# A change to a kernel

A Trainium2 kernel in Tile. Each change is traced through the code before it is run; then its result is given, and at the end why.

## The inputs

From the reference program:

~~~python
D_MODEL = 1024
BATCH = 1
SEQ = 1024
DEPTH = 2
EPS = 1e-6
D_FF = 4 * D_MODEL
N_EVEN = (DEPTH + 1) // 2
N_ODD = DEPTH // 2
CHUNK = 128
BLOCK_Q = 128
REL_BUCKETS = 32
REL_MAX_DIST = 128
N_BIAS_HEADS = 8
SSD_D_INNER = D_MODEL
SSD_HEAD_DIM = 64
SSD_HEADS = SSD_D_INNER // SSD_HEAD_DIM
SSD_GROUPS = 4
SSD_STATE = 128
SSD_CONV = 4
SSD_CONV_CH = SSD_D_INNER + 2 * SSD_GROUPS * SSD_STATE
DIFF_HEADS = N_BIAS_HEADS
DIFF_HEAD_DIM = D_MODEL // (2 * DIFF_HEADS)
DIFF_QK = DIFF_HEADS * 2 * DIFF_HEAD_DIM
DIFF_V = DIFF_HEADS * 2 * DIFF_HEAD_DIM
EVEN_SPLITS = (SSD_D_INNER, SSD_CONV_CH, SSD_HEADS, DIFF_QK, DIFF_QK, DIFF_V)
EVEN_IN = sum(EVEN_SPLITS)
EVEN_MIX = SSD_D_INNER + DIFF_V
RET_HEADS = 4
RET_QK_DIM = 128
RET_V_DIM = 256
ROPE_BASE = 10000.0
SWA_HEADS = N_BIAS_HEADS
SWA_KV_HEADS = 2
SWA_HEAD_DIM = 64
WINDOW = 128
ODD_IN = sum(ODD_SPLITS)
ODD_MIX = RET_HEADS * RET_V_DIM + SWA_HEADS * SWA_HEAD_DIM
_drawn_inputs = setup_inputs
def setup_inputs(seed: int = 0) -> dict:
    key = jax.random.key(seed)
    ks = jax.random.split(key, 24)
    def nrm(k, shape, scale):
        return jax.random.normal(k, shape, jnp.float32) * scale
    dt0 = jnp.exp(jax.random.uniform(ks[11], (N_EVEN, SSD_HEADS), jnp.float32,
                                     minval=math.log(1e-3), maxval=math.log(1e-1)))
    return {
        "x": nrm(ks[0], (BATCH, SEQ, D_MODEL), 1.0),
        "c": nrm(ks[1], (BATCH, D_MODEL), 1.0),
        "rel_bias": nrm(ks[2], (REL_BUCKETS, N_BIAS_HEADS), 0.5),
        "norm_gains": 1.0 + nrm(ks[3], (DEPTH, 4, D_MODEL), 0.05),
        "mod_w": nrm(ks[4], (DEPTH, 2, D_MODEL, 3 * D_MODEL), D_MODEL ** -0.5),
        "mod_b": nrm(ks[5], (DEPTH, 2, 3 * D_MODEL), 0.02),
        "mlp_w1": nrm(ks[6], (DEPTH, D_MODEL, D_FF), D_MODEL ** -0.5),
        "mlp_w2": nrm(ks[7], (DEPTH, D_FF, D_MODEL), D_FF ** -0.5),
        "e_w_in": nrm(ks[8], (N_EVEN, D_MODEL, EVEN_IN), D_MODEL ** -0.5),
        "e_conv_w": nrm(ks[9], (N_EVEN, SSD_CONV, SSD_CONV_CH), SSD_CONV ** -0.5),
        "e_conv_b": nrm(ks[10], (N_EVEN, SSD_CONV_CH), 0.02),
        "e_dt_bias": dt0 + jnp.log(-jnp.expm1(-dt0)),
        "e_A_log": jnp.log(jax.random.uniform(ks[12], (N_EVEN, SSD_HEADS), jnp.float32, minval=1.0, maxval=16.0)),
        "e_D": 1.0 + nrm(ks[13], (N_EVEN, SSD_HEADS), 0.05),
        "e_ssd_norm": 1.0 + nrm(ks[14], (N_EVEN, SSD_D_INNER), 0.05),
        "e_lambda": nrm(ks[15], (N_EVEN, 4, DIFF_HEAD_DIM), 0.1),
        "e_diff_norm": 1.0 + nrm(ks[16], (N_EVEN, 2 * DIFF_HEAD_DIM), 0.05),
        "e_w_out": nrm(ks[17], (N_EVEN, EVEN_MIX, D_MODEL), EVEN_MIX ** -0.5),
        "o_w_in": nrm(ks[18], (N_ODD, D_MODEL, ODD_IN), D_MODEL ** -0.5),
        "o_sinks": nrm(ks[19], (N_ODD, SWA_HEADS), 0.5),
        "o_w_out": nrm(ks[20], (N_ODD, ODD_MIX, D_MODEL), ODD_MIX ** -0.5),
    }
def setup_inputs(seed=0):
    import zlib
    import numpy as np
    out = dict(_drawn_inputs(seed))
    spreads = {}
    factors = {'e_conv_b': 5.84, 'e_D': 8.0, 'o_sinks': 8.0}
    for name, (base, spread) in spreads.items():
        noise = np.random.default_rng([zlib.crc32(name.encode()), seed]).standard_normal(out[name].shape)
        drawn = base * np.exp(spread * noise) if base else spread * noise
        out[name] = jnp.asarray(drawn.astype(out[name].dtype))
    for name, factor in factors.items():
        out[name] = (out[name] * factor).astype(out[name].dtype)
    return out
~~~

## The kernel

This version passes the check below. Parts that the changes do not touch are left out, as marked.

~~~python
import math
from collections import deque
from contextlib import ExitStack
import concourse.bass as bass
import concourse.tile as tile
from concourse import mybir
from concourse._compat import with_exitstack
F32 = mybir.dt.float32
F32R = mybir.dt.float32r
BF16 = mybir.dt.bfloat16
AF = mybir.ActivationFunctionType
ALU = mybir.AluOpType
AX = mybir.AxisListType
PSUM = bass.MemoryType.PSUM
DRAM = bass.MemoryType.DRAM
P = 128
D = 1024
NT = 8
EPS = 1e-6
EARLY = 150
LAM_INIT = 0.8 - 0.6 * math.exp(-0.3 * 0)
@with_exitstack
def trunk(ctx: ExitStack, tc: tile.TileContext, x, c, rel_bias, norm_gains, mod_w, mod_b, mlp_w1, mlp_w2,
          e_w_in, e_conv_w, e_conv_b, e_dt_bias, e_A_log, e_D, e_ssd_norm, e_lambda, e_diff_norm, e_w_out,
          o_w_in, o_sinks, o_w_out, k_mat, k_onehot, k_mask, k_rope, k_ret, out, subs=(0, 1, 2, 3)):
# ... lines 26 to 28 left out
    const = ctx.enter_context(tc.tile_pool(name="const", bufs=1))
    wp = ctx.enter_context(tc.tile_pool(name="wp", bufs=4))
    hp = ctx.enter_context(tc.tile_pool(name="hp", bufs=1))
    pg = ctx.enter_context(tc.tile_pool(name="pg", bufs=2, space=PSUM))
    pw = ctx.enter_context(tc.tile_pool(name="pw", bufs=2, space=PSUM))
    pt = ctx.enter_context(tc.tile_pool(name="pt", bufs=2, space=PSUM))
    dp = ctx.enter_context(tc.tile_pool(name="dp", bufs=1, space=DRAM))
    kmat = const.tile([P, 4, P], F32, name="kmat")
    nc.sync.dma_start(out=kmat, in_=k_mat.rearrange("n p c -> p n c"))
    ident, upper, ones = kmat[:, 0], kmat[:, 1], kmat[:, 3]
    expo = const.tile([P, 1], F32, name="expo")
    nc.gpsimd.memset(expo, -0.5)
    rows = wp.tile([P, 2, P], F32, tag="raw", name="rows", bufs=2)
    nc.gpsimd.memset(rows[:, 1], 0.0)
    cols = const.tile([P, 2, P], F32, name="cols")
    nc.sync.dma_start(out=rows[0:8, 0], in_=c[0].rearrange("(k p) -> k p", p=P))
    for s in range(4):
# ... lines 46 to 48 left out
        nc.sync.dma_start(out=rows[40 + 16 * s:56 + 16 * s, 0],
                          in_=mod_b[l, j, 0:2 * D].rearrange("(k p) -> k p", p=P))
# ... lines 51 to 54 left out
    for i in range(2):
        pc = pt.tile([P, 512], F32, tag="t", name=f"pcols{i}")
        nc.tensor.transpose(pc[:, 0:P], rows[:, i], ident)
        nc.vector.tensor_copy(out=cols[:, i], in_=pc[:, 0:P])
    cact = const.tile([P, 8], F32, name="cact")
    th0 = const.tile([P, 8], F32, name="th0")
    nc.scalar.activation(th0, cols[:, 0, 0:8], AF.Tanh, scale=0.5)
    nc.vector.scalar_tensor_tensor(out=cact, in0=th0, scalar=1.0, in1=cols[:, 0, 0:8], op0=ALU.add, op1=ALU.mult)
    nc.vector.tensor_scalar(out=cact, in0=cact, scalar1=0.5, scalar2=None, op0=ALU.mult)
    stat = ctx.enter_context(tc.tile_pool(name="stat", bufs=4))
# ... lines 65 to 74 left out
    bg_n = [0]
    def bg():
        for _ in range(min(bg_n[0], len(bgq))):
            bgq.popleft()()
    def split_w(shape, src):
        wh = wp.tile(shape, F32R, tag="wh", name="wh")
# ... lines 81 to 85 left out
        raw = wp.tile([P, 8, n], F32, tag="raw", name="raw", bufs=2)
# ... lines 87 to 89 left out
    def load_fm(w, c0, nft):
        res = []
        for f in range(0, nft, 2):
            n = min(2, nft - f) * P
            raw = raw_cols(w, c0 + f * P, n)
            for i in range(n // P):
                res.append(split_w([P, 8, P], raw[:, :, i * P:(i + 1) * P]))
        return res
    def load_group(w, r0):
        res = {}
        raws = []
        for fp in range(2):
            raw = wp.tile([P, 2, D], F32, tag="raw", name="raw", bufs=2)
# ... lines 103 to 110 left out
    gg = const.tile([P, D], F32, name="gg")
# ... lines 112 to 114 left out
    def fin_cols(s, pshift, pscale):
        a = const.tile([P, 8], F32, tag=f"a{s}", name=f"a{s}")
        b = const.tile([P, 8], F32, tag=f"b{s}", name=f"b{s}")
        mb = cols[:, 0, 40 + 16 * s:56 + 16 * s]
        nc.vector.tensor_tensor(out=b, in0=pshift, in1=mb[:, 0:8], op=ALU.add)
        nc.vector.tensor_tensor(out=a, in0=pscale, in1=mb[:, 8:16], op=ALU.add)
        nc.vector.scalar_tensor_tensor(out=a, in0=a, scalar=1.0, in1=cols[:, 0, 8 + 8 * s:16 + 8 * s],
                                       op0=ALU.add, op1=ALU.mult)
        mcol[s] = (a, b)
    def mod_first(boot, s, between):
# ... lines 125 to 128 left out
        mb = cols[:, 0, 40 + 16 * s:56 + 16 * s]
        for cp in range(4):
            ps = pg.tile([P, 512], F32, tag="g", name="pmod")
            for third in range(2):
                c0 = third * D + cp * 256
# ... lines 134 to 143 left out
            c2 = slice(cp * 2, cp * 2 + 2)
            nc.vector.tensor_tensor(out=b[:, c2], in0=ps[:, 0:2], in1=mb[:, cp * 2:cp * 2 + 2], op=ALU.add)
            nc.vector.tensor_tensor(out=a[:, c2], in0=ps[:, 2:4], in1=mb[:, 8 + cp * 2:10 + cp * 2], op=ALU.add)
            nc.vector.scalar_tensor_tensor(out=a[:, c2], in0=a[:, c2], scalar=1.0,
                                           in1=cols[:, 0, 8 + 8 * s + cp * 2:10 + 8 * s + cp * 2],
                                           op0=ALU.add, op1=ALU.mult)
            between(cp)
    def mod_tasks(s, third, fin):
        w, _ = mod_src(s)
        st = {}
        def block(kb):
            def go():
                if kb == 0:
                    st["acc"] = const.tile([P, D], F32, tag="macc", name="macc")
                acc = st["acc"]
                raw = wp.tile([P, 2, D], F32, tag="raw", name="raw", bufs=2)
                nc.sync.dma_start(out=raw, in_=w[kb * 256:(kb + 1) * 256, third * D:(third + 1) * D]
# ... lines 161 to 172 left out
    def gate_tasks(s):
        l, j = s // 2, s % 2
        def fin(acc):
            nc.sync.dma_start(out=gg, in_=mod_b[l, j, 2 * D:3 * D].partition_broadcast(P))
            for cc in range(2):
                sl = slice(cc * 512, (cc + 1) * 512)
                ps = pt.tile([P, 512], F32, tag="t", name="pgate")
                mm(ps, lhsT=ones, rhs=acc[:, sl], start=True, stop=True)
                nc.vector.tensor_tensor(out=gg[:, sl], in0=ps, in1=gg[:, sl], op=ALU.add)
            gp = const.tile([P, D], F32, tag="macc", name="gpost")
# ... lines 183 to 185 left out
    def col_tasks(s):
        st = {}
        def fin_t(which):
            def fin(acc):
                ps = pt.tile([P, 512], F32, tag="t", name="pmc")
# ... lines 191 to 200 left out
    xd = {s: dp.tile([NT, P, D], F32, tag=f"xd{s}", name=f"xd{s}") for s in range(3)}
    class Half:
        pass
    class Ypool:
        def __init__(self, boot=False):
            self.stack = ExitStack()
            self.u = self.stack.enter_context(tc.tile_pool(name="boot" if boot else "up", bufs=17, side="right",
                                                           reuse_waits="tile"))
            self.tmp = self.stack.enter_context(tc.tile_pool(name="tmp", bufs=2, side="right", reuse_waits="tile"))
            self.y = self.stack.enter_context(tc.tile_pool(name="yp", bufs=1, side="right", reuse_waits="tile"))
            self.Y = [None] * NT
        def close(self):
            self.stack.close()
    def pre_norm(yp, t, xsrc):
        junk = yp.tmp.tile([P, D], BF16, tag="junk", name="junk")
        ss = stat.tile([P, 1], F32, tag="ss2", name="ss2")
        nc.scalar.activation(junk, xsrc, AF.Square, accum_out=ss)
        r = rstd_of(ss, D)
        nc.vector.tensor_scalar(out=yp.Y[t], in0=xsrc, scalar1=r, scalar2=None, op0=ALU.mult)
    def post(yp, t, s):
        Y = yp.Y[t]
        junk = yp.tmp.tile([P, D], BF16, tag="junk", name="junk")
        ss = stat.tile([P, 1], F32, tag="ss", name="ss")
        nc.scalar.activation(junk, Y, AF.Square, accum_out=ss)
        r = rstd_of(ss, D)
        xt = yp.tmp.tile([P, D], F32, tag="x", name="xt")
# ... lines 227 to 233 left out
    def new_hT(hf):
        return tuple(hp.tile([P, 8, 512], F32R, tag=f"{n}{hf}", name=f"{n}{hf}") for n in ("hh", "hl"))
    def hT_cols(yp, hf, s, h, ks):
        a, b = mcol[s]
        hh, hl = h
        for k in ks:
            ps = pt.tile([P, 512], F32, tag="t", name="pht")
            for i in range(4):
                nc.tensor.transpose(ps[:, i * P:(i + 1) * P], yp.Y[hf * 4 + i][:, k * P:(k + 1) * P], ident)
# ... lines 243 to 246 left out
    def make_hT(yp, hf, s):
        h = new_hT(hf)
        hT_cols(yp, hf, s, h, range(8))
        return h
    hT = [None, None]
    def fm_unit(blk, hf):
        wh, wl = blk
        hh, hl = hT[hf]
        ps = pg.tile([P, 512], F32, tag="g", name="pg")
        for k in range(8):
            mm(ps, lhsT=wh[:, k], rhs=hh[:, k], start=(k == 0), stop=False)
            mm(ps, lhsT=wh[:, k], rhs=hl[:, k], start=False, stop=False)
            mm(ps, lhsT=wl[:, k], rhs=hh[:, k], start=False, stop=(k == 7))
        return ps
    def out_unit(yp, us, blks, t, cc, first):
        ps = pg.tile([P, 512], F32, tag="g", name="pg")
        tl = slice((t % 4) * P, (t % 4 + 1) * P)
        for f in range(4):
            uh, ul = us[t // 4][f]
# ... lines 266 to 269 left out
        if first and cc == 0 and yp.Y[t] is None:
            yp.Y[t] = yp.y.tile([P, D], F32, tag=f"Y{t}", name=f"Y{t}")
        dst = yp.Y[t][:, cc * 512:(cc + 1) * 512]
        if first:
# ... lines 274 to 276 left out
    def out_group(yp, us, blks, s, first, last):
        if not last:
            for cc in range(2):
                for t in range(NT):
                    out_unit(yp, us, blks, t, cc, first)
        else:
            xs = {}
            for t in range(NT):
                for cc in range(2):
                    out_unit(yp, us, blks, t, cc, first)
# ... lines 287 to 301 left out
    def mlp(yp, s, late):
        l = s // 2
        for ch in range(8):
            bg_n[0] = 1 if ch > 0 else 0
            blks = load_fm(mlp_w1[l], ch * 512, 4)
            us = [[], []]
            for hf in range(2):
                if ch == 0 and hf == 1:
                    late()
                for ft in range(4):
                    ps = fm_unit(blks[ft], hf)
# ... lines 313 to 319 left out
                    us[hf].append((uh, ul))
            gb = load_group(mlp_w2[l], ch * 512)
            if ch == 0:
                yp.Y = [None] * NT
            late = out_group(yp, us, gb, s, ch == 0, ch == 7)
        return late
    def tok_unit(blks, t, n):
        ps = pg.tile([P, 512], F32, tag="g", name="pg")
        hh, hl = hT[t // 4]
        tl = slice((t % 4) * P, (t % 4 + 1) * P)
        for k0, nk, (wh, wl) in blks:
            for i in range(nk):
# ... lines 332 to 336 left out
    def proj_tok(w, c0, n, evac, early=False, ts=range(NT)):
        raw = raw_cols(w, c0, n)
# ... lines 339 to 342 left out
        if early:
            units(range(4))
            return lambda: units(range(4, NT))
        units(ts)
    def proj_fm(w, c0, nft, evac, early=False):
        blks = load_fm(w, c0, nft)
        if early:
            for f, blk in enumerate(blks):
                evac(f, 0, fm_unit(blk, 0))
            def rest():
                for f, blk in enumerate(blks):
                    evac(f, 1, fm_unit(blk, 1))
            return rest
        for f, blk in enumerate(blks):
            for hf in range(2):
                evac(f, hf, fm_unit(blk, hf))
    def silu2(pool, dst, src, n):
# ... lines 360 to 376 stand in the diff
            nc.vector.tensor_tensor(out=ks[oth, m, sl], in0=ps[own, :], in1=ks[own, m, sl].bitcast(F32),
                                    op=ALU.subtract)
    def qk(ps, q, mq, ks, mk, qsl, ksl):
        qh, ql = q
        mm(ps, lhsT=qh[:, mq, qsl], rhs=ks[:, mk, ksl], start=True, stop=False)
        rows_ = slice(mk * 64, mk * 64 + 64)
        mm(ps, lhsT=ql[rows_, qsl], rhs=ks[rows_, mk, ksl], start=False, stop=True)
    def softplus(pool, v):
        n = v.shape[1]
        t = [pool.tile([P, n], F32, tag=f"sp{i}", name=f"sp{i}") for i in range(4)]
        nc.vector.scalar_tensor_tensor(out=t[0], in0=v, scalar=-1.0, in1=v, op0=ALU.mult, op1=ALU.max)
        nc.scalar.activation(t[0], t[0], AF.Exp, scale=-1.0)
        nc.vector.tensor_scalar(out=t[1], in0=t[0], scalar1=2.0, scalar2=None, op0=ALU.add)
        nc.vector.reciprocal(out=t[1], in_=t[1])
        nc.vector.tensor_tensor(out=t[0], in0=t[0], in1=t[1], op=ALU.mult)
        nc.vector.tensor_tensor(out=t[1], in0=t[0], in1=t[0], op=ALU.mult)
        nc.vector.tensor_scalar(out=t[2], in0=t[1], scalar1=1.0 / 17, scalar2=None, op0=ALU.mult)
        for d in (15, 13, 11, 9, 7, 5, 3):
            nc.vector.scalar_tensor_tensor(out=t[2], in0=t[2], scalar=1.0 / d, in1=t[1], op0=ALU.add, op1=ALU.mult)
        nc.vector.scalar_tensor_tensor(out=t[2], in0=t[2], scalar=1.0, in1=t[0], op0=ALU.add, op1=ALU.mult)
# ... lines 397 to 431 stand in the diff
                    nc.scalar.copy(out=uh, in_=ps)
                    nc.vector.tensor_tensor(out=ul, in0=ps, in1=uh.bitcast(F32), op=ALU.subtract)
                else:
                    nc.scalar.activation(uh, ps, AF.Copy, scale=col)
                    nc.vector.scalar_tensor_tensor(out=ul, in0=ps, scalar=col, in1=uh.bitcast(F32),
                                                   op0=ALU.mult, op1=ALU.subtract)
            return dst
        def finish(self):
            yp = Ypool()
# ... lines 441 to 451 stand in the diff
                        out_unit(yp, [None, us], self.gb, t, cc, i == 1)
            n = len(self.order)
            for i in range(2, n):
# ... lines 455 to 461 stand in the diff
    vd = dp.tile([8, P * 384], F32, name="vd")
    def bias_rows(boot):
        rb = boot.tile([32, 8], F32, name="rb", bufs=1)
        nc.sync.dma_start(out=rb, in_=rel_bias)
        rbb = const.tile([32, 8, P], F32, tag="macc", name="rbb")
        nc.vector.tensor_copy(out=rbb, in_=rb.unsqueeze(2).broadcast_to([32, 8, P]))
        one = wp.tile([32, 384], F32, tag="wh", name="onehot")
        nc.sync.dma_start(out=one, in_=k_onehot)
        msk = wp.tile([P, 384], F32, tag="wl", name="msk")
        nc.sync.dma_start(out=msk, in_=k_mask[0, 0:384].partition_broadcast(P))
        v = hp.tile([P, 8, 384], F32, tag="hl1", name="vrows")
# ... lines 473 to 479 left out
    def even_mixer(prev, late):
        bg_n[0] = 0
# ... lines 482 to 484 left out
        yd = [dp.tile([P, 8, 512], F32, tag=f"ye{g}", name=f"ye{g}") for g in range(4)]
        ssq = const.tile([P, 8, 4], F32, name="ssq")
        with ExitStack() as st:
            mp = st.enter_context(tc.tile_pool(name="ssd", bufs=1, side="right", reuse_waits="tile"))
            cw = mp.tile([P, 5, 16], F32, name="cw")
            nc.vector.tensor_scalar(out=cw[:, 0:4], in0=cols[:, 1, 0:64].rearrange("p (i k) -> p i k", i=4),
                                    scalar1=0.5, scalar2=None, op0=ALU.mult)
            nc.vector.tensor_scalar(out=cw[:, 4], in0=cols[:, 0, 104:120], scalar1=0.5, scalar2=None, op0=ALU.mult)
            hv = mp.tile([P, 3, 16], F32, name="hv")
            for i, src in enumerate((e_dt_bias, e_A_log, e_D)):
# ... lines 495 to 503 left out
            def time_steps():
# ... lines 505 to 511 left out
                for lhs, dst in ((upper, ecs), (kmat[:, 2], d2e), (ones, cdec)):
                    ps = pt.tile([P, 512], F32, tag="t", name="pcs")
                    mm(ps[:, 0:P], lhsT=lhs, rhs=dA.rearrange("p c h -> p (c h)"), start=True, stop=True)
                    nc.scalar.activation(dst.rearrange("p c h -> p (c h)"), ps[:, 0:P], AF.Exp)
            def conv_in(c0, early=False):
                xc = mp.tile([P, 3 + D], F32, tag="xc", name="xc", bufs=2)
                nc.gpsimd.memset(xc[:, 0:3], 0.0)
                put = lambda f, hf, ps: nc.scalar.copy(out=xc[:, 3 + hf * 512:515 + hf * 512], in_=ps)
                if not early:
                    return xc, proj_fm(w, c0, 1, put)
                with tc.high_priority(offset=EARLY):
                    return xc, proj_fm(w, c0, 1, put, True)
            conv_b = None
            for g in range(4):
                zs = mp.tile([P, 8, 256], F32, tag="zs", name="zs", bufs=2)
                if g == 0:
                    blks = []
                    for k0, nk in ((0, 3), (3, 3), (6, 2)):
                        raw = wp.tile([P, nk, 272], F32, tag="raw", name="raw", bufs=2)
                        rows_w = w[k0 * P:(k0 + nk) * P]
# ... lines 532 to 534 left out
                        blks.append((k0, nk, split_w([P, nk, 272], raw)))
# ... lines 536 to 540 left out
                    with tc.high_priority(offset=EARLY):
                        z_dt(range(4))
                    conv_b = conv_in(2048, early=True)
                    z_dt(range(4, NT))
# ... lines 545 to 548 left out
                def conv(key, ft, c0, given=None):
                    xc, rest = given or conv_in(c0)
                    if rest:
                        rest()
                    ft_c = ft
                    h = mp.tile([P, D], F32, tag="ch", name="ch", bufs=2)
                    nc.vector.tensor_scalar(out=h, in0=xc[:, 0:D], scalar1=cw[:, 0, ft_c:ft_c + 1],
                                            scalar2=cw[:, 4, ft_c:ft_c + 1], op0=ALU.mult, op1=ALU.add)
                    for i in range(1, 4):
                        nc.vector.scalar_tensor_tensor(out=h, in0=xc[:, i:i + D], scalar=cw[:, i, ft_c:ft_c + 1],
                                                       in1=h, op0=ALU.mult, op1=ALU.add)
                    o = mp.tile([P, D], F32, tag=f"fm{key}", name=f"fm{key}")
# ... lines 561 to 568 left out
                hsl = slice(4 * g, 4 * g + 4)
                for ci in range(NT):
                    sl = slice(ci * P, (ci + 1) * P)
# ... lines 572 to 574 left out
                    for i, (eng, src) in enumerate(((nc.vector, dAh.bitcast(F32)), (nc.gpsimd, dAl))):
# ... lines 576 to 580 left out
                    mm(ps[:, 1, 0:P], lhsT=fm["b"][:, sl], rhs=fm["c"][:, sl], start=True, stop=True)
# ... lines 582 to 586 left out
                    px = pt.tile([P, 512], F32, tag="t", name="pxt")
                    for i, key in enumerate(("x0", "x1", "b")):
                        nc.tensor.transpose(px[:, i * P:(i + 1) * P], fm[key][:, sl], ident)
# ... lines 590 to 599 left out
                    py = pt.tile([P, 512], F32, tag="t", name="py")
# ... lines 601 to 603 left out
                    if ci:
                        mm(py[:, 256:512], lhsT=fm["c"][:, sl], rhs=state, start=True, stop=True)
# ... lines 606 to 613 left out
                    nc.sync.dma_start(out=yd[g // 2][:, ci, (g % 2) * 256:(g % 2) * 256 + 256],
                                      in_=y.rearrange("p r d -> p (r d)"))
                    if ci < NT - 1:
# ... lines 617 to 630 left out
        nc.vector.tensor_scalar(out=ssum, in0=ssum, scalar1=1.0 / D, scalar2=EPS, op0=ALU.mult, op1=ALU.add)
        nc.gpsimd.tensor_tensor(out=rs, in0=ssum, in1=expo.broadcast_to([P, 8]), op=ALU.pow)
        with ExitStack() as st:
            mp = st.enter_context(tc.tile_pool(name="diff", bufs=1, side="right", reuse_waits="tile"))
            dn = const.tile([P, 1], F32, name="dn")
            nc.vector.tensor_scalar(out=dn, in0=cols[:, 1, 64:65], scalar1=1.0 - LAM_INIT, scalar2=None, op0=ALU.mult)
# ... lines 637 to 642 left out
            nc.scalar.activation(lsum, lsum, AF.Exp)
            nlam = mp.tile([P, 1], F32, name="nlam")
            nc.vector.scalar_tensor_tensor(out=nlam, in0=lsum[:, 1:2], scalar=-LAM_INIT, in1=lsum[:, 0:1],
                                           op0=ALU.add, op1=ALU.subtract)
            vs = {}
            def v_half(h):
                if h % 2 == 1 and h < 7 or h == 0:
                    vs[(h + 1) // 2] = mp.tile([P, 8, 256], F32, tag="v", name="v", bufs=2)
                if h < 7:
                    i = (h + 1) // 2
# ... lines 653 to 668 stand in the diff
                    both = pw.tile([P, 2, 512], F32, tag="s", name="psc2") if nk <= 512 else None
                    for m in range(2):
# ... lines 671 to 677 stand in the diff
                                                       op0=ALU.add, op1=ALU.max, accum_out=mx[:, 0:1])
                        if nk > near:
                            nc.vector.reduce_max(out=mx[:, 1:2], in_=ps[:, 0:nk - near], axis=AX.X)
                            nc.vector.tensor_scalar(out=mx[:, 2:3], in0=mx[:, 0:1], scalar1=mx[:, 1:2], scalar2=-1.0,
                                                    op0=ALU.max, op1=ALU.mult)
                        else:
                            nc.vector.tensor_scalar(out=mx[:, 2:3], in0=mx[:, 0:1], scalar1=-1.0, scalar2=None,
                                                    op0=ALU.mult)
                        p = mp.tile([P, D], F32, tag=f"p{m}", name=f"p{m}", bufs=2 - m)
                        nc.scalar.activation(p[:, 0:nk], ps[:, 0:nk], AF.Exp, bias=mx[:, 2:3], accum_out=mx[:, 3:4])
# ... lines 688 to 695 left out
                    nc.vector.scalar_tensor_tensor(out=at[:, 0:nk], in0=prob[1][:, 0:nk], scalar=rc[:, 2:3],
                                                   in1=at[:, 0:nk], op0=ALU.mult, op1=ALU.add)
                    aTs = []
                    for k0 in range(0, qb + 1, 4):
                        n = min(4, qb + 1 - k0)
                        pst = pt.tile([P, 512], F32, tag="t", name="pat")
                        for i in range(n):
                            nc.tensor.transpose(pst[:, i * P:(i + 1) * P], at[:, (k0 + i) * P:(k0 + i + 1) * P], ident)
                        aT = mp.tile([P, 4, P], F32, tag="aT", name="aT", bufs=3)
                        nc.any.tensor_copy(out=aT[:, 0:n], in_=pst[:, 0:n * P].rearrange("p (i q) -> p i q", q=P))
                        aTs.append(aT)
                    po = pt.tile([P, 512], F32, tag="t", name="pav")
                    for kb in range(qb + 1):
                        mm(po[:, 0:P], lhsT=aTs[kb // 4][:, kb % 4], rhs=vs[h // 2][:, kb, (h % 2) * P:(h % 2 + 1) * P],
                           start=(kb == 0), stop=(kb == qb))
                    sq = mp.tile([P, P], BF16, tag="sq", name="sq", bufs=2)
                    ss = stat.tile([P, 1], F32, tag="ssd_", name="ssd_")
                    nc.scalar.activation(sq, po[:, 0:P], AF.Square, scale=rc[:, 0:1], accum_out=ss)
                    r = rstd_of(ss, P, tag="rdiff")
                    nc.vector.tensor_scalar(out=ys[:, qb], in0=po[:, 0:P], scalar1=r, scalar2=rc[:, 0:1],
# ... lines 716 to 722 stand in the diff
        late()
        prev.close()
        w = o_w_in[0]
# ... lines 726 to 738 stand in the diff
            nc.gpsimd.tensor_tensor(out=sw, in0=sw, in1=rope[:, 1, sl], op=ALU.mult)
            nc.vector.tensor_tensor(out=dst[:, sl], in0=dst[:, sl], in1=sw, op=ALU.add)
        rest = []
        def ret_q(pool, h, early=False):
            qT = pool.tile([P, D], F32, tag="qT", name="qT")
            rest.append(proj_fm(w, h * P, 1, lambda f, hf, ps: roped(qT, hf, ps), early))
            return qT
        def ret_k(pool, h, early=False):
            kT = pool.tile([P, D], F32, tag="kT", name="kT")
            rest.append(proj_fm(w, 512 + h * P, 1, lambda f, hf, ps: roped(kT, hf, ps), early))
            return kT
        def ret_v(pool, h, early=False):
            v = pool.tile([P, 8, 256], F32, tag="v", name="v")
            rest.append(proj_tok(w, 1024 + h * 256, 256, lambda t, ps: nc.scalar.copy(out=v[:, t], in_=ps), early))
# ... lines 753 to 762 stand in the diff
            nc.sync.dma_start(out=sk, in_=o_sinks[0].partition_broadcast(P))
            far = mp.tile([P, 8], F32, name="far")
            nc.sync.dma_start(out=far, in_=rel_bias[31].partition_broadcast(P))
            nc.vector.tensor_tensor(out=sk, in0=sk, in1=far, op=ALU.subtract)
            wm = mp.tile([P, 256], F32, name="wm")
            nc.sync.dma_start(out=wm, in_=k_mask[1, 127:127 + P * 383].rearrange("(p n) -> p n", n=383)[:, 0:256])
            ks = [mp.tile([P, 2, D], F32R, name=f"ks{i}") for i in range(2)]
            vT = mp.tile([P, D], F32, name="vT")
            v = mp.tile([P, 8, P], F32, name="vs")
            def k_both(f, hf, ps):
                sl = slice(hf * 512, (hf + 1) * 512)
                half = (slice(0, 64), slice(64, 128))
                for kv in range(2):
                    own = ks[kv][half[kv], kv, sl]
                    nc.scalar.copy(out=own, in_=ps[half[kv], :])
                    nc.scalar.copy(out=ks[kv][half[1 - kv], 1 - kv, sl], in_=ps[half[kv], :])
                    for dst in (ks[kv][half[1 - kv], kv, sl], ks[kv][half[kv], 1 - kv, sl]):
                        nc.vector.tensor_tensor(out=dst, in0=ps[half[kv], :], in1=own.bitcast(F32), op=ALU.subtract)
            proj_fm(w, 3584, 1, k_both)
            proj_fm(w, 3712, 1, lambda f, hf, ps: nc.scalar.copy(out=vT[:, hf * 512:(hf + 1) * 512], in_=ps))
            for c0 in range(0, 8, 4):
                pv = pt.tile([P, 512], F32, tag="t", name="pv")
                for i in range(4):
                    nc.tensor.transpose(pv[:, i * P:(i + 1) * P], vT[:, (c0 + i) * P:(c0 + i + 1) * P], ident)
                nc.vector.tensor_copy(out=v[:, c0:c0 + 4], in_=pv.rearrange("p (c d) -> p c d", d=P))
            for i in range(4):
                kv = i // 2
                bt = mp.tile([P, 2, 256], F32, tag="bt", name="bt", bufs=2)
# ... lines 791 to 798 stand in the diff
                    nk = (b + 1) * P - k0
                    nb = nk // P
                    ps = pw.tile([P, 2, 512], F32, tag="s", name="pswa")
                    mx = stat.tile([P, 4, 2], F32, tag="mxs", name="mxs")
                    pr = mp.tile([P, 2, 256], F32, tag="pr", name="pr", bufs=2)
                    for m in range(2):
                        pm = ps[:, m, 0:nk]
                        qk(pm, q, m, ks[kv], m, slice(b * P, (b + 1) * P), slice(k0, k0 + nk))
                        nc.vector.tensor_tensor_reduce(out=pm, in0=pm, in1=bt[:, m, 256 - nk:256], scale=1.0,
                                                       scalar=-3.0e38, op0=ALU.add, op1=ALU.max,
# ... lines 809 to 811 left out
                    for m in range(2):
                        nc.scalar.activation(pr[:, m, 0:nk], ps[:, m, 0:nk], AF.Exp, bias=mx[:, 1, m:m + 1],
# ... lines 814 to 818 left out
                    pst = pt.tile([P, 512], F32, tag="t", name="pat")
                    for m in range(2):
                        for j in range(nb):
                            c0 = (m * nb + j) * P
                            nc.tensor.transpose(pst[:, c0:c0 + P], pr[:, m, j * P:(j + 1) * P], ident)
                    aT = mp.tile([P, 4, P], F32, tag="aT", name="aT", bufs=2)
                    nc.any.tensor_copy(out=aT[:, 0:2 * nb], in_=pst[:, 0:2 * nb * P].rearrange("p (r q) -> p r q", q=P))
                    po = pt.tile([P, 512], F32, tag="t", name="pav")
                    for m in range(2):
                        for j in range(nb):
                            mm(po[:, m * 64:(m + 1) * 64], lhsT=aT[:, m * nb + j],
                               rhs=v[:, k0 // P + j, kv * 64:kv * 64 + 64], start=(j == 0), stop=(j == nb - 1))
                    ys = mp.tile([P, 2, 64], F32, tag="ys", name="ys", bufs=2)
                    nc.vector.tensor_tensor(out=ys, in0=po[:, 0:P].rearrange("p (r d) -> p r d", r=2),
                                            in1=mx[:, 2].unsqueeze(2).broadcast_to([P, 2, 64]), op=ALU.mult)
# ... lines 834 to 839 stand in the diff
            proj_tok(w, 2048 + h * 256, 256, lambda t, ps: silu2(rb, sg[:, t], ps, 256))
            qx = rb.tile([P, 8, P], F32, tag="qx", name="qx")
            nc.vector.tensor_tensor(out=qx, in0=qT.rearrange("p (c l) -> p c l", l=P),
                                    in1=ret[:, h, P:2 * P].unsqueeze(1).broadcast_to([P, 8, P]), op=ALU.mult)
            kz = rb.tile([P, 8, P], F32, tag="kz", name="kz")
            for c0 in range(0, 8, 4):
                pk = pt.tile([P, 512], F32, tag="t", name="pkz")
                for i in range(4):
                    nc.tensor.transpose(pk[:, i * P:(i + 1) * P], kT[:, (c0 + i) * P:(c0 + i + 1) * P], ident)
                nc.scalar.activation(kz[:, c0:c0 + 4], pk.rearrange("p (c d) -> p c d", d=P), AF.Copy,
                                     scale=ret[:, h, 2 * P:2 * P + 1])
            g128 = math.exp(P * math.log(1.0 - 2.0 ** (-5.0 - h)))
            state = ys = None
            for ci in range(NT):
                sl = slice(ci * P, (ci + 1) * P)
                ps = pw.tile([P, 2, 512], F32, tag="s", name="pret")
                mm(ps[:, 1, 0:P], lhsT=kT[:, sl], rhs=qT[:, sl], start=True, stop=True)
                sc = rb.tile([P, P], F32, tag="sc", name="sc", bufs=2)
                nc.vector.tensor_tensor(out=sc, in0=ps[:, 1, 0:P], in1=ret[:, h, 0:P], op=ALU.mult)
# ... lines 859 to 862 left out
                if ci < NT - 1:
                    kvp = ps[:, 1, 256:512]
                    mm(kvp, lhsT=kz[:, ci], rhs=v[:, ci], start=True, stop=True)
                    new = rb.tile([P, 256], F32, tag="state", name="state", bufs=2)
# ... lines 867 to 872 left out
                sq = rb.tile([P, 256], BF16, tag="sq", name="sq")
                ss = stat.tile([P, 1], F32, tag="ssr", name="ssr")
                nc.scalar.activation(sq, o, AF.Square, accum_out=ss)
                r = rstd_of(ss, 256, tag="rret")
                r2 = stat.tile([P, 1], F32, tag="r2", name="r2")
                nc.vector.tensor_scalar(out=r2, in0=r, scalar1=0.5, scalar2=None, op0=ALU.mult)
                if ci % 2 == 0:
                    ys = rb.tile([P, 2, 256], F32, tag="ys", name="ys", bufs=2)
                nc.vector.scalar_tensor_tensor(out=ys[:, ci % 2], in0=o, scalar=r2, in1=sg[:, ci],
                                               op0=ALU.mult, op1=ALU.mult)
# ... lines 883 to 889 stand in the diff
    yp = Ypool(boot=True)
    def load_x(t):
        yp.Y[t] = yp.y.tile([P, D], F32, tag=f"Y{t}", name=f"Y{t}")
        nc.sync.dma_start(out=yp.Y[t], in_=x[0].rearrange("(t p) d -> t p d", p=P)[t])
        pre_norm(yp, t, yp.Y[t])
    for t in range(4):
        load_x(t)
    vrows = bias_rows(yp.u)
    hT[0] = new_hT(0)
    def between(cp):
# ... lines 900 to 915 left out
def host_consts():
# ... lines 917 to 931 left out
    half = 64
    inv = np.power(np.float32(10000.0), -np.arange(half, dtype=np.float32) / np.float32(half)).astype(np.float32)
    ang = np.arange(D, dtype=np.float32)[None, :] * inv[:, None]
    cos, sin = np.cos(ang), np.sin(ang)
    k_rope = np.stack([np.concatenate([cos, cos]), np.concatenate([-sin, sin])]).astype(np.float32)
    lg = np.log(1.0 - 2.0 ** (-5.0 - np.arange(4)))
    rel = i[None, :] - i[:, None]
    k_ret = np.zeros((4, P, 2 * P + 1), np.float32)
    for h in range(4):
        k_ret[h, :, 0:P] = np.where(rel >= 0, np.exp(np.maximum(rel, 0) * lg[h]), 0) * P ** -0.5
        k_ret[h, :, P:2 * P] = np.exp((i + 1) * lg[h])[None]
        k_ret[h, :, 2 * P] = np.exp((P - 1 - i) * lg[h]) * P ** -0.5
    return {"k_mat": k_mat, "k_onehot": k_onehot, "k_mask": k_mask, "k_rope": k_rope, "k_ret": k_ret}
_INS = ["x", "c", "rel_bias", "norm_gains", "mod_w", "mod_b", "mlp_w1", "mlp_w2", "e_w_in", "e_conv_w", "e_conv_b",
        "e_dt_bias", "e_A_log", "e_D", "e_ssd_norm", "e_lambda", "e_diff_norm", "e_w_out", "o_w_in", "o_sinks",
        "o_w_out"]
_OUTS = [((1, 1024, 1024), "float32")]
def kernel(**inputs):
    import numpy as _np
    import concourse.bacc as _bacc
    import concourse.tile as _tile
    from concourse import mybir as _mybir
    from concourse.bass_utils import run_bass_kernel_spmd as _run
    nc = _bacc.Bacc("TRN2", target_bir_lowering=False, num_devices=1)
    arrays, args = {}, []
    given = {name: _np.ascontiguousarray(inputs[name]) for name in _INS}
    given.update(host_consts())
    for name, a in given.items():
        arrays[f"in_{name}_dram"] = a
        args.append(nc.dram_tensor(f"in_{name}_dram", a.shape, _mybir.dt.from_np(a.dtype), kind="ExternalInput").ap())
    for i, (shape, dtype) in enumerate(_OUTS):
        dt = _mybir.dt.from_np(_np.dtype(dtype))
        args.append(nc.dram_tensor(f"out_{i}_dram", shape, dt, kind="ExternalOutput").ap())
    with _tile.TileContext(nc, schedule_with_timeline_sim=True) as tc:
        trunk(tc, *args)
    r = _run(nc, [arrays], core_ids=[0])
    return r.results[0]["out_0_dram"]
~~~

## The check

Each version is built for the chip and then run in the instruction-level simulator with its race detector on. The run must end, and the outputs must be finite and agree with the reference within bounds. A version can fail by a data race, a semaphore race, a deadlock, NaN or inf, wrong values, a read of memory that it has not written, or a refusal by the build. The simulator fills memory that was never written with NaN and refuses most reads of bytes that still belong to an earlier tile. Tile gives a tile its slot at its first write; tiles of one tag take their slots in the order in which the code first writes them, while other ready work may be reordered; a deadlock over slots is found when the kernel is built.

## Change 1, to the kernel above

~~~diff
--- before.py
+++ after.py
@@ -360,17 +360,15 @@
         th = pool.tile([P, n], F32, tag="th", name="th", bufs=2)
         nc.scalar.activation(th, src, AF.Tanh, scale=0.5)
         nc.vector.scalar_tensor_tensor(out=dst, in0=th, scalar=1.0, in1=src, op0=ALU.add, op1=ALU.mult)
-    def q_stack(q, hf, ps):
+    def q_stack(q, sl, ps):
         qh, ql = q
-        sl = slice(hf * 512, (hf + 1) * 512)
         for m in range(2):
             own, oth = slice(m * 64, m * 64 + 64), slice(64 - m * 64, 128 - m * 64)
             nc.scalar.activation(qh[own, m, sl], ps[own, :], AF.Copy, scale=0.125)
             nc.scalar.activation(qh[oth, m, sl], ps[own, :], AF.Copy, scale=0.125)
             nc.vector.scalar_tensor_tensor(out=ql[own, sl], in0=ps[own, :], scalar=0.125,
                                            in1=qh[own, m, sl].bitcast(F32), op0=ALU.mult, op1=ALU.subtract)
-    def k_stack(ks, hf, ps):
-        sl = slice(hf * 512, (hf + 1) * 512)
+    def k_stack(ks, sl, ps):
         for m in range(2):
             own, oth = slice(m * 64, m * 64 + 64), slice(64 - m * 64, 128 - m * 64)
             nc.scalar.copy(out=ks[own, m, sl], in_=ps[own, :])
@@ -397,35 +395,35 @@
         nc.vector.tensor_scalar(out=t[3], in0=v, scalar1=0.0, scalar2=None, op0=ALU.max)
         nc.vector.scalar_tensor_tensor(out=v, in0=t[2], scalar=2.0, in1=t[3], op0=ALU.mult, op1=ALU.add)
     class MixerOut:
-        def __init__(self, s, w, yd, order, row_scale, colscale):
+        def __init__(self, s, w, yd, order, row_scale, colscale, room):
             self.s, self.w, self.yd, self.order = s, w, yd, order
             self.row_scale, self.colscale = row_scale, colscale
             self.y03 = hp.tile([P, 4, D], F32, tag="hh1", name="y03")
             self.Y = [self.y03[:, t] for t in range(4)]
-            yr = self.load("hh0", (0, 1), 0)
             for i, tag in enumerate(("hl1", "hl0")):
+                if i:
+                    yr = hp.tile([P, 8, 512], F32, tag="hh0", name="yr")
+                    room = [yr[:, 2 * n:2 * n + 2] for n in range(2)]
+                for n in range(2):
+                    nc.sync.dma_start(out=room[n], in_=yd[order[i]][:, 2 * n:2 * n + 2])
+                yr = [room[t // 2][:, t % 2] for t in range(4)]
                 u = hp.tile([P, 8, 512], F32R, tag=tag, name="u03")
-                us = self.half(i, 0, yr[:, i], [(u[:, 2 * f], u[:, 2 * f + 1]) for f in range(4)], pg, "g")
+                us = self.half(i, 0, yr, [(u[:, 2 * f], u[:, 2 * f + 1]) for f in range(4)], pg, "g")
                 self.gb = load_group(w, order[i] * 512)
                 for cc in range(2):
                     for t in range(4):
                         out_unit(self, [us, None], self.gb, t, cc, i == 0)
-        def load(self, tag, groups, hf):
-            yr = hp.tile([P, 2, 4, 512], F32, tag=tag, name="yr")
-            for n, i in enumerate(groups):
-                nc.sync.dma_start(out=yr[:, n], in_=self.yd[self.order[i]][:, hf * 4:hf * 4 + 4])
-            return yr
         def half(self, i, hf, yr, dst, pool, tag):
             g = self.order[i]
             if self.row_scale(g) is not None:
                 for t in range(4):
-                    nc.vector.tensor_scalar(out=yr[:, t], in0=yr[:, t],
+                    nc.vector.tensor_scalar(out=yr[t], in0=yr[t],
                                             scalar1=self.row_scale(g)[:, hf * 4 + t:hf * 4 + t + 1],
                                             scalar2=None, op0=ALU.mult)
             for f in range(4):
                 ps = pool.tile([P, 512], F32, tag=tag, name="pyt")
                 for j in range(4):
-                    nc.tensor.transpose(ps[:, j * P:(j + 1) * P], yr[:, j, f * P:(f + 1) * P], ident)
+                    nc.tensor.transpose(ps[:, j * P:(j + 1) * P], yr[j][:, f * P:(f + 1) * P], ident)
                 uh, ul = dst[f]
                 col = self.colscale(g, f)
                 if col is None:
@@ -441,11 +439,12 @@
             yp.Y[0:4] = self.Y
             def u_tiles():
                 return [tuple(yp.u.tile([P, 512], F32R, tag="u", name="u") for _ in range(2)) for _ in range(4)]
-            yr = self.load("hl1", (0, 1), 1)
+            yr = hp.tile([P, 2, 4, 512], F32, tag="hl1", name="yr")
             for i in (1, 0):
-                us = self.half(i, 1, yr[:, i], u_tiles(), pt, "t")
+                nc.sync.dma_start(out=yr[:, i], in_=self.yd[self.order[i]][:, 4:8])
+                us = self.half(i, 1, [yr[:, i, t] for t in range(4)], u_tiles(), pt, "t")
                 if i == 0:
-                    bg_n[0] = 5
+                    bg_n[0] = 2
                     self.gb = load_group(self.w, self.order[0] * 512)
                 for cc in range(2):
                     for t in range(4, 8):
@@ -455,7 +454,7 @@
                 bg_n[0] = 5
                 yr = hp.tile([P, 8, 512], F32, tag=("hh0", "hl0")[i % 2], name="yr")
                 nc.sync.dma_start(out=yr, in_=self.yd[self.order[i]])
-                us = [self.half(i, hf, yr[:, hf * 4:hf * 4 + 4], u_tiles(), pt, "t") for hf in range(2)]
+                us = [self.half(i, hf, [yr[:, hf * 4 + t] for t in range(4)], u_tiles(), pt, "t") for hf in range(2)]
                 gb = load_group(self.w, self.order[i] * 512)
                 late = out_group(yp, us, gb, self.s, False, i == n - 1)
             return yp, late
@@ -653,16 +652,19 @@
                     proj_tok(w, 5136 + i * 256, 256, lambda t, ps: nc.scalar.copy(out=vs[i][:, t], in_=ps),
                              ts=range(8) if h == 0 else range(4) if h % 2 else range(4, 8))
             for h in range(8):
-                q = (mp.tile([P, 2, D], F32R, tag="qh", name="qh", bufs=2),
-                     mp.tile([P, D], F32R, tag="ql", name="ql", bufs=2))
-                ks = mp.tile([P, 2, D], F32R, tag="ks", name="ks", bufs=2)
-                proj_fm(w, 3088 + h * P, 1, lambda f, hf, ps: q_stack(q, hf, ps))
+                q = [(mp.tile([P, 2, 512], F32R, tag=f"qh{i}", name=f"qh{i}", bufs=2),
+                      mp.tile([P, 512], F32R, tag=f"ql{i}", name=f"ql{i}", bufs=2)) for i in range(2)]
+                ks = [mp.tile([P, 2, 512], F32R, tag=f"ks{i}", name=f"ks{i}", bufs=2) for i in range(2)]
+                wq, wk = load_fm(w, 3088 + h * P, 1)[0], load_fm(w, 4112 + h * P, 1)[0]
+                q_stack(q[1], slice(0, 512), fm_unit(wq, 1))
+                k_stack(ks[1], slice(0, 512), fm_unit(wk, 1))
                 v_half(h)
-                proj_fm(w, 4112 + h * P, 1, lambda f, hf, ps: k_stack(ks, hf, ps))
+                k_stack(ks[0], slice(0, 512), fm_unit(wk, 0))
+                q_stack(q[0], slice(0, 512), fm_unit(wq, 0))
                 bt = mp.tile([P, 256], F32, tag="bt", name="bt", bufs=2)
                 bias_tile(bt, h)
                 ys = mp.tile([P, 8, P], F32, tag="ys", name="ys")
-                for qb in range(NT):
+                for qb in reversed(range(NT)):
                     nk = (qb + 1) * P
                     near = min(nk, 256)
                     prob, sums = [], []
@@ -671,7 +673,8 @@
                         ps = both[:, m] if nk <= 512 else pw.tile([P, D], F32, tag="s", name="psc")
                         for n0 in range(0, nk, 512):
                             n1 = min(n0 + 512, nk)
-                            qk(ps[:, n0:n1], q, m, ks, m, slice(qb * P, nk), slice(n0, n1))
+                            qk(ps[:, n0:n1], q[qb // 4], m, ks[n0 // 512], m,
+                               slice(qb % 4 * P, qb % 4 * P + P), slice(0, n1 - n0))
                         mx = stat.tile([P, 4], F32, tag="mx", name="mx")
                         nc.vector.tensor_tensor_reduce(out=ps[:, nk - near:nk], in0=ps[:, nk - near:nk],
                                                        in1=bt[:, 256 - near:256], scale=1.0, scalar=-3.0e38,
@@ -716,7 +719,8 @@
                                             op0=ALU.mult, op1=ALU.mult)
                 nc.sync.dma_start(out=yd[2 + h // 4][:, :, (h % 4) * P:(h % 4 + 1) * P], in_=ys)
             mo = MixerOut(0, e_w_out[0], yd, (0, 1, 2, 3), lambda g: rs if g < 2 else None,
-                          lambda g, f: cols[:, 0, 120 + g * 4 + f:121 + g * 4 + f] if g < 2 else dn)
+                          lambda g, f: cols[:, 0, 120 + g * 4 + f:121 + g * 4 + f] if g < 2 else dn,
+                          [mp.tile([P, 2, 512], F32, tag=f"qh{i}", name="yr", bufs=2) for i in range(2)])
         return mo.finish()
     def odd_mixer(prev, late):
         bg_n[0] = 0
@@ -726,13 +730,15 @@
         yd = [dp.tile([P, 8, 512], F32, tag=f"yo{g}", name=f"yo{g}") for g in range(3)]
         outer = ExitStack()
         ra = outer.enter_context(tc.tile_pool(name="reta", bufs=1, side="right", reuse_waits="tile"))
-        rope = ra.tile([P, 2, D], F32, name="rope")
-        nc.sync.dma_start(out=rope, in_=k_rope.rearrange("i p t -> p i t"))
-        ret = ra.tile([P, 4, 2 * P + 1], F32, name="ret")
-        nc.sync.dma_start(out=ret, in_=k_ret.rearrange("h p n -> p h n"))
+        tab = {}
+        def rope_pool(pool):
+            tab["pool"] = pool
+            tab["rope"] = pool.tile([P, 2, D], F32, name="rope")
+            nc.sync.dma_start(out=tab["rope"], in_=k_rope.rearrange("i p t -> p i t"))
         def roped(dst, hf, ps):
+            rope = tab["rope"]
             sl = slice(hf * 512, (hf + 1) * 512)
-            sw = ra.tile([P, 512], F32, tag="sw", name="sw", bufs=2)
+            sw = tab["pool"].tile([P, 512], F32, tag="sw", name="sw", bufs=2)
             nc.scalar.copy(out=sw[0:64], in_=ps[64:128, :])
             nc.scalar.copy(out=sw[64:128], in_=ps[0:64, :])
             nc.vector.tensor_tensor(out=dst[:, sl], in0=ps, in1=rope[:, 0, sl], op=ALU.mult)
@@ -753,10 +759,12 @@
             return v
         def ret_proj(pool, h, early=False):
             return ret_q(pool, h, early), ret_k(pool, h, early), ret_v(pool, h, early)
-        with tc.high_priority(offset=EARLY):
-            first = ret_proj(ra, 0, True)
-        for f in rest:
-            f()
+        with tc.tile_pool(name="rope0", bufs=1, side="right", reuse_waits="tile") as pool:
+            rope_pool(pool)
+            with tc.high_priority(offset=EARLY):
+                first = ret_proj(ra, 0, True)
+            for f in rest:
+                f()
         with ExitStack() as st:
             mp = st.enter_context(tc.tile_pool(name="swa", bufs=1, side="right", reuse_waits="tile"))
             sk = mp.tile([P, 8], F32, name="sink")
@@ -791,8 +799,9 @@
                 for m in range(2):
                     bias_tile(bt[:, m], 2 * i + m)
                 nc.gpsimd.tensor_tensor(out=bt, in0=bt, in1=wm.unsqueeze(1).broadcast_to([P, 2, 256]), op=ALU.add)
-                q = (mp.tile([P, 2, D], F32R, tag="qh", name="qh"), mp.tile([P, D], F32R, tag="ql", name="ql"))
-                proj_fm(w, 3072 + i * P, 1, lambda f, hf, ps: q_stack(q, hf, ps))
+                q = (mp.tile([P, 2, D], F32R, tag="qh", name="qh", bufs=2),
+                     mp.tile([P, D], F32R, tag="ql", name="ql", bufs=2))
+                proj_fm(w, 3072 + i * P, 1, lambda f, hf, ps: q_stack(q, slice(hf * 512, (hf + 1) * 512), ps))
                 sks = sk[:, 2 * i:2 * i + 2]
                 for b in range(NT):
                     k0 = max(b - 1, 0) * P
@@ -834,6 +843,9 @@
                     nc.sync.dma_start(out=yd[2][:, b, i * P:(i + 1) * P], in_=ys.rearrange("p r d -> p (r d)"))
         rb = outer.enter_context(tc.tile_pool(name="retb", bufs=1, side="right", reuse_waits="tile"))
         bg_n[0] = 1
+        ret = rb.tile([P, 4, 2 * P + 1], F32, name="ret")
+        nc.sync.dma_start(out=ret, in_=k_ret.rearrange("h p n -> p h n"))
+        rope_pool(rb)
         for h in range(4):
             qT, kT, v = first if h == 0 else ret_proj((ra, rb)[h % 2], h)
             sg = rb.tile([P, 8, 256], F32, tag="sg", name="sg", bufs=2)
@@ -883,7 +895,8 @@
                 if ci % 2:
                     nc.sync.dma_start(out=yd[h // 2][:, ci - 1:ci + 1, (h % 2) * 256:(h % 2) * 256 + 256], in_=ys)
         bg_n[0] = 0
-        mo = MixerOut(2, o_w_out[0], yd, (2, 0, 1), lambda g: None, lambda g, f: None)
+        mo = MixerOut(2, o_w_out[0], yd, (2, 0, 1), lambda g: None, lambda g, f: None,
+                      [hp.tile([P, 8, 512], F32, tag="hh0", name="yr")[:, 2 * i:2 * i + 2] for i in range(2)])
         outer.close()
         return mo.finish()
     s0 = subs[0]
~~~

### Trace

1. Hunks in the diff's order.
 - `q_stack`/`k_stack` take a slice `sl` instead of `hf`.
 - `MixerOut.__init__` takes `room`. The first group's rows for t 0..3 go to `room`; the second group's go to a new `hp` tile, tag `hh0`. `load` is removed, and `half` indexes a list `yr[t]`, `yr[j]`.
 - `finish` loads `hl1` per group, sets `bg_n[0] = 2`, and passes lists.
 - The diff heads split `q` and `ks` into halves (tags `qh0`, `qh1`, `ql0`, `ql1`, `ks0`, `ks1`), reorder the projections around `v_half`, and run `qb` in reverse.
 - The even call passes `room` from tags `qh0`, `qh1` of pool `diff`.
 - The odd mixer puts `rope` and `sw` in pool `rope0`, then in `retb`, and moves `ret` into `retb`. SWA `qh`, `ql` get bufs=2.
 - The odd call passes `room` from a comprehension over `hp.tile(..., tag="hh0")`.

2. Stack functions. With `sl = slice(0, 512)`, `qh[own, m, sl]` is 64 x 512 in a [P, 2, 512] tile, and `ps[own, :]` is 64 x 512. `ql[own, sl]` fits [P, 512]. The SWA caller passes `slice(hf * 512, (hf + 1) * 512)`, the former slice. Both callers of `q_stack` and the printed callers of `k_stack` match the new signature.

3. Scores. For qb=7: nk=1024, q[1], columns 384:512, keys n0=0 from ks[0] 0:512 and n0=512 from ks[1] 0:512. For qb=4: nk=640, q[1] 0:128, ks[0] full, ks[1] 0:128. For qb=3: nk=512, q[0] 384:512, ks[0] only, in `both[:, m]`. For qb=0: q[0] 0:128, ks[0] 0:128. Each output piece stays within one 512-column bank. Both halves of `q` and `ks` are written by the four stack calls before the loop, so the indices hold.

4. Does reversed `qb` break a carried value? `ys[:, qb]` is written for every qb and stored after the loop. `mx`, `p`, `at` and `aT` are made or rewritten per trip over 0:nk. Lines 688-695 are left out; the printed ones carry nothing across trips.

5. Do the weight slots run out? `wq` and `wk` hold two `wh` slots of 4 and two `wl` of 4 while `v_half(h)` splits its weights. Lines 339-342 are left out, so the number of blocks for 256 columns is unseen. An eight-row split of 256 columns in 4 KiB blocks (the size `[P, 8, P]` uses) would need two, making exactly four. Nothing printed shows an overrun. After `v_half`, `fm_unit(wk, 0)` and `fm_unit(wq, 0)` release both.

6. Even `MixerOut`. `room` has two tiles with different tags, `qh0` and `qh1`, each bufs=2 and 4 KiB, equal in size to the F32R heads' tiles. The slots taken come from h=6, whose readers are done by then in code order. `room[0]` gets rows 0:2, `room[1]` rows 2:4, and `yr[3]` is `room[1][:, 1]`. Both can be live together. For i=1 a new `hh0` tile takes over from `hT[0]`, last read by `fm_unit(wq, 0)` of h=7. The constructor call is still inside the `with`, so pool `diff` is open. In `finish`, the `hl1` tile follows the `u` of i=0, which is done. The even site can proceed.

7. `bg_n[0] = 2` lowers the background tasks taken at one place. The call sites of `bg` are in left-out lines. Whether the queue still drains cannot be settled here, and no fault is shown.

8. Odd tables. `rope_pool(pool)` writes `rope` before `ret_proj(ra, 0, True)` reads `tab["rope"]`. All `rest` functions run within that `with`. Later `rope_pool(rb)` replaces it before head 1 calls `roped`. `ret` (4112 bytes) is loaded before its first use `ret[:, h, P:2 * P]`. `ra` loses rope 8 KiB, sw 4 KiB and ret about 4 KiB, while SWA gains 12 KiB for `qh`/`ql`. The sum does not grow there, and `retb` gains what `reta` gave up.

9. Odd `room`: `[hp.tile([P, 8, 512], F32, tag="hh0", name="yr")[:, 2 * i:2 * i + 2] for i in range(2)]`. Is that one tile sliced twice, or two tiles? The call stands inside the comprehension's element, so Python evaluates it for i=0 and again for i=1: tile A, sliced 0:2, and tile B, sliced 2:4. `hp` is `tc.tile_pool(name="hp", bufs=1)`, and no bufs override is given. A and B share one slot.

10. Can A and B take turns in that slot? In `__init__`, i=0, `nc.sync.dma_start(out=room[0], ...)` is A's first write and takes the slot once `hT[0]`'s `hh0` is released. `dma_start(out=room[1], ...)` is B's first write and must wait until every access to A is over. `yr = [A0, A1, B0, B1]`. `row_scale` is None, so only the transposes read them.

11. `half` by hand with `pool=pg`, tag `g`, bufs=2:
 - f=0: ps0 takes slot 0. j=0,1 read A; j=2,3 read B and wait for B's DMA. The evacuation to `uh`, `ul` needs all of ps0.
 - f=1: ps1 takes slot 1. j=0,1 read A and j=2,3 wait for B, so its evacuation waits too.
 - f=2: ps2 needs ps0's slot, which is not released before its evacuation. The transposes of A for f=2 cannot be issued.
 - f=3: the same, behind ps1. The last reads of A are f=3, j=0 and j=1.
 
 So B's DMA waits for A's release. A's release waits for the f=3 transposes, those wait for a `g` slot, that slot waits for the evacuation of ps0, and that evacuation waits for B's data. The cycle is closed.

12. Could reordering break it? Hoisting A's transposes for f=2 and f=3 needs two more `g` slots, and `pg` has two in all. No other `hh0` slot exists. Tiles of one tag are first written in code order, so B cannot come before A, and the reverse order would cycle likewise. No schedule escapes it.

13. Weighing. The even mixer, the split heads and the table moves show no printed fault. Steps 5 and 7 rest partly on unseen lines. The odd mixer's two `hh0` tiles, live together in a bufs=1 tag, give a cycle certain on every schedule, and slot cycles surface when the kernel is built. No access runs before that, so neither a race nor stale data can be met first. The forecast is a deadlock reported at build, in the third sublayer's `MixerOut`.

Verdict before the run: it deadlocks (chance of passing: 3 in 100).

### Result

The version deadlocked.

~~~text
DeadlockException: Deadlock detected!
Tile yr_19859 (needed by I-19862, InstDMACopy from kernel.py::408) is waiting for a slot of tag 'hh0' of pool 'hp' (bufs=1); all of that tag's slots are held by yr_19858.
Tile pyt_19878 (needed by I-19879, InstMatmult from kernel.py::426) is waiting for a slot of tag 'g' of pool 'pg' (bufs=2); all of that tag's slots are held by pyt_19864, pyt_19871.
Tile raw_20390 (needed by I-20391, InstDMACopy from kernel.py::103) is waiting for a slot of tag 'raw' (without tag= or offset=, a tile's tag is its name) of pool 'wp' (bufs=2); all of that tag's slots are held by raw_20056, raw_20058.
Tile wh_20060 (needed by I-20061, InstTensorCopy from kernel.py::81) is waiting for a slot of tag 'wh' (without tag= or offset=, a tile's tag is its name) of pool 'wp' (bufs=4); all of that tag's slots are held by wh_19896, wh_19900, wh_19904, wh_19908.
Tile xt_20739 (needed by I-20740, InstDMACopy from kernel.py::228) is waiting for a slot of tag 'x' of pool 'tmp' (bufs=2); all of that tag's slots are held by xt_20651, xt_20691.
If the tiles on a line above must be live at the same time, raise bufs= for their tag or give some of them another tag.
  line 978, in kernel: with _tile.TileContext(nc, schedule_with_timeline_sim=True) as tc:
~~~

## Trying a fix

Steps 9 to 11 found this. `yr_19859` is tile B, waiting for tag `hh0` (`hp`, bufs=1), which A, `yr_19858`, holds; `pyt_19878` is f=2's `ps`, behind `pyt_19864` and `pyt_19871`. The repair allocates one tile and slices it twice.

~~~diff
--- before.py
+++ after.py
@@ -896,6 +896,7 @@
                     nc.sync.dma_start(out=yd[h // 2][:, ci - 1:ci + 1, (h % 2) * 256:(h % 2) * 256 + 256], in_=ys)
         bg_n[0] = 0
+        yr = hp.tile([P, 8, 512], F32, tag="hh0", name="yr")
         mo = MixerOut(2, o_w_out[0], yd, (2, 0, 1), lambda g: None, lambda g, f: None,
-                      [hp.tile([P, 8, 512], F32, tag="hh0", name="yr")[:, 2 * i:2 * i + 2] for i in range(2)])
+                      [yr[:, 2 * i:2 * i + 2] for i in range(2)])
         outer.close()
         return mo.finish()
~~~

Both `room` slices now belong to one `hh0` tile, so both DMAs can land before the transposes and the `g` slots turn over. The second group's tile follows once those reads end. The slot size is unchanged, so no space is added. The remaining risk is a fault that the deadlock hid, such as the order of the background tasks under `bg_n[0] = 2`, or a race; nothing printed points to one. Chance of passing: 88 in 100.

The patched version passed the check.

The patched version passed: with one `hh0` tile sliced twice the build ends, and the split heads, the even `room` and the moved tables raised no fault in the check; it was not run on a chip. The patch cures the fault and gives up nothing of the change. The passing run tested all hunks together, so no hunk is proven alone. The forecast that no space is added holds: tag and shape are unchanged.

## Why change 1 failed

The rule that decides the case: each `tile()` call makes a tile of its own, and tiles of one tag share its `bufs` slots, so two tiles that must be live together need two slots. The number of slots comes from `bufs` in the code and the message; that a tile gets its slot at its first write is stated under "The check". Before the change one tile, `yr = self.load("hh0", (0, 1), 0)`, served both groups.

On a chip. The build stops while the instructions are being ordered, so no program exists and nothing reaches a chip.

The trace in hindsight. Steps 9 to 11 decided it, and they hold. The message's `raw`, `wh` and `xt` lines are likely work queued behind the cycle. The recounts hold: `ret` is 4 x 257 x 4 = 4112 bytes, and `reta` loses 8 KiB, 4 KiB and 4112 bytes against 12 KiB gained by SWA. Step 5 guessed the number of blocks from left-out lines, step 4 relied partly on lines left out, and step 7 could not close the background queue. The deadlock did not settle all of these three. The patched version ran with them in place and passed, so none makes the check fail, though the left-out lines stay unseen. Its pass also covers the values of the split heads and the moved tables.

To carry over. When a change builds a list of slices from a pool's tile, check whether the `tile()` call sits inside the comprehension: each trip makes a new tile. Then compare the number of tiles that must be live together with the tag's `bufs`. Slots of another tag can be what makes them overlap: here the two `g` slots keep the last reads of A from being issued before B's data is there.
